# A change to a kernel

A Trainium2 kernel in raw Bass. Each change is traced through the code before it is run; then its result is given, and at the end why.

## The inputs

From the reference program:

~~~python
D_MODEL = 1024
BATCH = 1
SEQ = 256
DEPTH = 1
GRID_W = 64
CTX_LEN = 256
HEAD_DIM = 64
A_HEADS = 4
A_KV_HEADS = 2
A_WIDTH = A_HEADS * HEAD_DIM
A_KV_WIDTH = A_KV_HEADS * HEAD_DIM
HY_WIDTH = 256
HY_ORDER = 2
HY_IN = (HY_ORDER + 1) * HY_WIDTH
HY_BANDS = 16
HY_EMB_DIM = 1 + 2 * HY_BANDS
HY_HIDDEN = 64
HY_FILTER_CH = 2 * HY_ORDER * HY_WIDTH
HY_FAST_DECAY = 0.3
HY_SLOW_DECAY = 1.5
HY_TARGET = 1e-2
D_HEADS = 4
D_VALUE_DIM = 2 * HEAD_DIM
D_WIDTH = D_HEADS * D_VALUE_DIM
D_QK_WIDTH = D_HEADS * 2 * HEAD_DIM
MIX_WIDTH = A_WIDTH + HY_WIDTH + D_WIDTH
IN_SPLITS = (A_WIDTH, A_WIDTH + A_KV_WIDTH, A_WIDTH + 2 * A_KV_WIDTH, A_WIDTH + 2 * A_KV_WIDTH + HY_IN, A_WIDTH + 2 * A_KV_WIDTH + HY_IN + D_QK_WIDTH, A_WIDTH + 2 * A_KV_WIDTH + HY_IN + 2 * D_QK_WIDTH)
IN_WIDTH = A_WIDTH + 2 * A_KV_WIDTH + HY_IN + 2 * D_QK_WIDTH + D_WIDTH
D_FF = 2816
ROPE_THETA = 10000.0
Q_BLOCK = 128
EPS = 1e-6
DEPTH_2 = 2
HEAD_DIM_2 = D_MODEL // 16
SB_HEADS = 6
def setup_inputs(seed=0):
    out = dict(first_inputs(seed))
    for name, value in second_inputs(seed + 1).items():
        if name != "x":
            out[name + "_2"] = value
    return out
def setup_inputs(seed=0):
    import zlib
    import numpy as np
    out = dict(_drawn_inputs(seed))
    spreads = {}
    factors = {'norm1_g': 7.772,
     'norm2_g': 6.061,
     'qn_a': 8.0,
     'kn_a': 8.0,
     'qn_d': 8.0,
     'kn_d': 8.0,
     'lam_q1': 7.451,
     'lam_k1': 8.0,
     'lam_q2': 7.361,
     'lam_k2': 8.0,
     'hy_conv_b': 4.648,
     'hy_fb3': 5.408,
     'hy_freq': 8.0,
     'g_out': 6.52,
     'ffn_conv_b': 8.0,
     'sb_qn_g_2': 8.0,
     'sb_kn_g_2': 8.0,
     'ml_conv_b_2': 4.542,
     'ml_i_b_2': 64.0,
     'sg_vn_g_2': 64.0,
     'sg_b_2': 64.0,
     'out_g_2': 14.049,
     'norm2_g_2': 28.017}
    for name, (base, spread) in spreads.items():
        noise = np.random.default_rng([zlib.crc32(name.encode()), seed]).standard_normal(out[name].shape)
        drawn = base * np.exp(spread * noise) if base else spread * noise
        out[name] = jnp.asarray(drawn.astype(out[name].dtype))
    for name, factor in factors.items():
        out[name] = (out[name] * factor).astype(out[name].dtype)
    return out
~~~

## The kernel

This version passes the check below. Parts that the changes do not touch are left out, as marked.

~~~python
import math
from contextlib import ExitStack
import numpy as np
import concourse.bass as bass
from concourse import mybir
ALU = mybir.AluOpType
ACT = mybir.ActivationFunctionType
F32 = mybir.dt.float32
U32 = mybir.dt.uint32
AX = mybir.AxisListType
P = 128
D = 1024
KC = D // P
T = 256
TB = T // P
HD = 64
EPS = 1e-6
QK_HEADS = 4 + 8 + 2 + 8
A_COLS = QK_HEADS * HD
X_COLS = A_COLS + 128 + 512
Q_COLS = 768
C_COLS = X_COLS - Q_COLS
C_HEADS = 10
IN_TILES = [(0, 384), (384, 384), (768, 512), (1280, 512), (1792, 256)]
HY = 256
FF = 2816
FC = FF // P
MODS_BEFORE_ATTENTION = 7
LAM_INIT = 0.8 - 0.6 * math.exp(-0.3 * 0)
LAYERS = 2
SBH = 6
MLH = 6
Z_TILES = [(0, 384), (384, 384), (768, 384), (1152, 384), (1536, 396), (1932, 512)]
Z_COLS = 2444
SBV0, MLV0, MLO0, IF0, SG0 = 768, 1152, 1536, 1920, 1932
IN2 = Z_COLS + 768
PH = 8
NK = 128
TOPK = 16
EXPERTS = NK * NK
# ... lines 41 to 50 stand in the diff
BATCH = 4
GBATCHES = TD // BATCH
# ... lines 53 to 62 stand in the diff
    return min(GBATCHES, max(0, -(-(m - FIRST_GATED) * GBATCHES // slots)))
def pairs_before(n):
    return next(m for m in range(PAIRS_U + 1) if gated_before(m) > n)
C1 = {}
_at = 0
for _name, _n in [("bmod", 48), ("n1g", 8), ("n2g", 8), ("hcw", 18), ("hcb", 6), ("gout", 8),
                  ("fcw", 66), ("fcb", 22), ("fb1", 1), ("fb2", 1), ("freq", 1)]:
    C1[_name] = _at
    _at += _n
C1_COLS = _at
C2 = {}
_at = 0
for _name, _n in [("n1g", 8), ("n2g", 8), ("mcw", 24), ("mcb", 6), ("outg", 8), ("qg", 1), ("kg", 1),
                  ("sgb", 4), ("ifb", 12), ("vng", 256)]:
    C2[_name] = _at
    _at += _n
C2_COLS = _at
class Jobs:
    def __init__(self, full, free):
        self.full, self.free = full, free
        self.where = {}
        self.restart()
    def restart(self):
        self.used = [0] * len(self.full)
    def place(self, name, bank):
# ... lines 88 to 90 left out
        bank, n = self.where[name]
        eng.wait_ge(self.full[bank], n + 1)
    def wait_read(self, eng, name):
        bank, n = self.where[name]
        eng.wait_ge(self.free[bank], n + 1)
# ... lines 96 to 106 left out
def build(nc, ins, out):
    ctx = ExitStack()
    with ctx:
# ... lines 110 to 116 left out
        jobs = Jobs(psum_full, psum_free)
        XT = sb("XT", [P, KC, T])
        HT = sb("HT", [P, KC, T])
        arena = sb("arena", [P, ARENA])
        WR = arena[:, 0:WSLOTS * WSIZE].rearrange("p (n c) -> p n c", n=WSLOTS)
        SQF = arena[:, WSLOTS * WSIZE:MAIN]
# ... lines 123 to 136 left out
        small = sb("small", [P, 2 * ROWS])
# ... lines 138 to 210 left out
        a_at[0] = wa_at + 2 * (SELECT_AFTER + 2) * TD
# ... lines 212 to 216 left out
        EQ = take(4, 256)
        PROD = take(4, 256)
        BA, BB, BP, BV, BI, BJ, GATE = (take(TB * NSEL) for _ in range(7))
        assert a_at[0] <= wa_at + XTILES * TD
        a_at[0] = wa_at + XTILES * TD
        GR = [SQF[:, n * D:(n + 1) * D] for n in range(4)] + [take(D) for _ in range(RING - 4)]
        XNS = take(D)
        oh_at = a_at[0]
        OH = take(4, BATCH, P)
        SELT = take(3, TD)
        KEYS = view(oh_at, 16 * NK)
        YP = view(oh_at, D)
        EG, ACTV = (small[:, n * ROWS:(n + 1) * ROWS] for n in range(2))
        GG = CP2[:, C2["vng"]:C2["vng"] + ROWS]
        steps_act, steps_dve = sem("steps_act"), sem("steps_dve")
        weights_in = [sem(f"weights_in{i}") for i in range(WSLOTS)]
        S1 = {n: sem(n) for n in (
            "consts_in", "x_in", "ctx_in", "silu_exp", "y_done", "filters_in", "params_in", "gain_in",
            "silu_c_ready", "x_squared", "ctx_squared", "sq_rooted", "normed", "h_ready", "sine_in",
            "sine_out", "filter_abs", "filter_norm", "lam_dots", "lam_exps", "heads_squared", "heads_mean",
            "heads_rooted", "heads_ready", "score_max", "probs_mixed", "yf_ready", "y_squared", "y_mean",
            "y_rooted", "y_ready", "conv_a", "gelu_a", "gated")}
        S2 = {n: sem(n) for n in (
            "layer_params_in", "keys_in", "gate_in", "sb_wexp", "y2_done", "l_squared", "l_rooted",
# ... lines 241 to 247 stand in the diff
        rows_used = sem("rows_used")
        at_rest, cleared, tick, out_written = sem("at_rest"), sem("cleared"), sem("tick"), sem("out_written")
        def s(name):
            return S1[name] if name in S1 else S2[name]
        ctx.enter_context(nc.allow_non_contiguous_dma("layouts"))
        block = ctx.enter_context(nc.Block())
        loads = []
        ITEMS = [("A", b, h) for b in range(TB) for h in range(4)] + \
                [("D", b, h) for b in range(TB) for h in range(4)]
        LF = GA[:, 0:2, 0:MLH]
        GATE_A = GA[:, 2:4, 0:MLH]
        QA = view(one_end, TB * 2, 2 * HD)
        STAT = view(one_end + 512, 4, 24)
        def mod_rows(t):
            return SQF[:, 3072 + (t % 2) * 512:3584 + (t % 2) * 512] if t >= MODS_BEFORE_ATTENTION else \
                view(kt_at + A_COLS, 1024)[:, (t % 2) * 512:(t % 2 + 1) * 512]
        def item_parts(i):
            kind, b, h = ITEMS[i]
            return [(HD * (h // 2), h % 2, 0)] if kind == "A" else [(HD * j, 2 + h, 1 + h) for j in range(2)]
        def exps_before(i):
            return sum(len(item_parts(n)) for n in range(i))
        def mixes_before(i):
            return sum(ITEMS[n][0] == "D" for n in range(i))
        def bc(ap, *shape):
# ... lines 272 to 277 left out
        def _(pe):
# ... lines 279 to 281 left out
            def begin(name, banks=range(8)):
                bank = banks[turn.get(tuple(banks), 0) % len(banks)]
                turn[tuple(banks)] = turn.get(tuple(banks), 0) + 1
# ... lines 285 to 299 left out
            def layer_weights(name, c0, width):
                return weights(lambda layer: ins[name][bass.ds(layer * P, P), c0:c0 + width], width)
# ... lines 302 to 310 left out
            def channel_job(name, w, rhs, cols, banks=range(8), ready=None):
                ps = begin(name, banks)
# ... lines 313 to 318 left out
            def token_job(name, w, lhs, b, c0, width, ready=None, banks=range(8)):
                ps = begin(name, banks)
# ... lines 321 to 326 left out
            def transposes(name, parts, rows=P, banks=range(8)):
                ps = begin(name, banks)
                for j, part in enumerate(parts):
                    last = pe.transpose(ps[0:rows, j * P:(j + 1) * P], part, IDENT)
                end(last, name)
# ... lines 332 to 394 left out
            for t, (c0, width) in enumerate(IN_TILES):
# ... lines 396 to 401 left out
                for b in range(TB):
                    if b == TB - 1:
                        used_up.append(tile)
                    token_job(f"zx{t}{b}", w, HT, b, 0, width)
# ... lines 406 to 411 left out
            for t in range(2):
# ... lines 413 to 415 left out
                for j in range(3):
                    if j == 2:
                        used_up.append(tile)
                    channel_job(f"hy{3 * t + j}", w, HT, [j * P])
# ... lines 420 to 515 left out
            for t in range(2):
# ... lines 517 to 521 left out
                for j in range(2):
                    if j == 1:
                        used_up.append(tile)
                    channel_job(f"wo{2 * t + j}", w, HT, [j * 256, j * 256 + P])
# ... lines 526 to 531 left out
            def up(f):
                tile, w = weights(ins["w_up"][f], WSIZE)
                w = w.rearrange("p (k n) -> p k n", k=KC)
                channel_job(f"fa{f}", w, HT, [0, P], range(4), (s("h_ready"), 2) if f == 0 else None)
                used_up.append(tile)
                channel_job(f"fv{f}", w, HT, [2 * P, 3 * P], range(4))
# ... lines 538 to 558 left out
            with pe.Fori(0, LAYERS) as layer:
                pe.sem_inc(at_rest, 1)
                pe.wait_ge(cleared, layer + 1)
                pe.sem_inc(tick, 1)
# ... lines 563 to 566 left out
                def token_tile(t, between=lambda: None):
# ... lines 568 to 570 left out
                    for b in range(TB):
# ... lines 572 to 574 left out
                        token_job(f"z{t}{b}", w, HT, b, 0, width, (s("l_normed"), 0) if (t, b) == (4, 0) else None,
                                  (6, 7) if (t, b) == (2, 1) else range(8))
                token_tile(4)
                for t in range(2):
                    tile, w = layer_weights("w_in_2", KC * (Z_COLS + 384 * t), KC * 384)
                    w = w.rearrange("p (k n) -> p k n", k=KC)
                    for j in range(3):
                        if j == 2:
                            used_up.append(tile)
                        channel_job(f"mq{3 * t + j}", w, HT, [j * P])
# ... lines 585 to 672 left out
                for g in range(4):
                    if g % 2 == 0:
                        pe.wait_ge(s("y2_ready"), g // 2 + 1)
                    transposes(f"y2t{g}", [Y2[:, b, (2 * g + j) * P:(2 * g + j + 1) * P]
                                           for j in range(2) for b in range(TB)])
                for t in range(2):
                    tile, w = layer_weights("w_out_2", t * WSIZE, WSIZE)
                    w = w.rearrange("p (k n) -> p k n", k=KC)
                    if t == 0:
                        for g in range(4):
                            jobs.wait_read(pe, f"y2t{g}")
                    for j in range(2):
                        if j == 1:
                            used_up.append(tile)
                        channel_job(f"lo{2 * t + j}", w, HT, [j * 256, j * 256 + P])
                square_sums("ls2", 0, (s("l_squared"), 4))
                pe.wait_ge(s("keys_in"), 16)
                def sub_scores(t, b):
                    jobs.wait_read(pe, f"pq{2 * t + 1}")
                    name = f"sc{b}{t}"
                    ps = begin(name)
                    for j in range(4):
                        last = mm(ps[:, j * NK:(j + 1) * NK], QP[:, 4 * t + j, b * P:(b + 1) * P],
                                  KEYS[:, (4 * t + j) * NK:(4 * t + j + 1) * NK], True, True)
                    end(last, name)
                for t in range(4):
                    tile, w = layer_weights("peer_wq_2", t * WSIZE, WSIZE)
                    w = w.rearrange("p (k n) -> p k n", k=KC)
                    for j in range(2):
                        if j == 1:
                            used_up.append(tile)
                        channel_job(f"pq{2 * t + j}", w, HT, [j * 256, j * 256 + P],
# ... lines 705 to 710 stand in the diff
                    tile, w = weights(lambda layer: ins["peer_ut_2"][bass.ds(layer * (XQ * P) + q * P, P), :], WSIZE)
                    w = w.rearrange("p (k n) -> p k n", k=KC)
                    for a in range(2):
                        if a == 1:
                            used_up.append(tile)
                        ps = begin(f"u{2 * q + a}", LOWER)
                        for x in range(2):
                            c = (2 * a + x) * P
                            for k in range(KC):
                                last = mm(ps[:, x * TD:(x + 1) * TD], w[:, k, c:c + P], HT[:, k, ROW_TOKENS:T],
                                          k == 0, k == KC - 1)
                        end(last, f"u{2 * q + a}")
                        if 2 * q + a == SELECT_AFTER:
                            selections()
                        for n in range(gated_before(2 * q + a), gated_before(2 * q + a + 1)):
                            gate_tiles(n)
                def selections():
                    pe.wait_ge(s("gate_ready"), 1)
                    for b in range(TB):
                        own = slice(b * NSEL, (b + 1) * NSEL)
                        transposes(f"sel{b}", [x[:, own] for x in (BI, BJ, GATE)], banks=UPPER)
                def gate_tiles(n):
                    pe.wait_ge(s("onehot"), n + 1)
                    if n >= len(UPPER):
                        pe.wait_ge(s("g_stored"), n - len(UPPER) + 1)
                    ps = begin(f"g{n}", UPPER)
                    for x in range(BATCH):
                        last = mm(ps[:, x * P:(x + 1) * P], OH[:, 2 * (n % 2) + 1, x, :], OH[:, 2 * (n % 2), x, :], True, True)
                    end(last, f"g{n}")
                def expert_values(q):
                    tile, w = weights(lambda layer: ins["peer_v_2"].rearrange("l e d -> (l e) d")[
                        bass.ds(layer * EXPERTS + q * (4 * P), 4 * P), :].rearrange("(a j) d -> j a d", a=4), WSIZE)
                    w = w.rearrange("p (a d) -> p a d", a=4)
                    for a in range(4):
                        i = 4 * q + a
                        if i % 2 == 0 and gated_before(i // 2):
                            jobs.wait_read(pe, f"u{i // 2}")
                        for m in range(KC):
                            last = mm(psum[4 + m // 2][:, (m % 2) * T + ROW_TOKENS:(m % 2 + 1) * T], w[:, a, m * P:(m + 1) * P],
                                      WA[:, i, :], i == 0 and m % 2 == 0, False)
                    last.then_inc(s("v_used"), 1)
                    tile["last"] = (s("v_used"), q + 1)
                def row_values():
                    pe.wait_ge(s("yp_ready"), 1)
                    for m in range(KC):
                        c = (m % 2) * T
                        last = mm(psum[4 + m // 2][:, c:c + ROW_TOKENS], YP[0:ROW_TOKENS, m * P:(m + 1) * P],
# ... lines 758 to 766 stand in the diff
                for n, bank in enumerate(UPPER):
                    jobs.place(f"y{n}", bank)
                    pe.wait_ge(psum_free[bank], jobs.where[f"y{n}"][1])
                for q in range(XQ):
                    expert_values(q)
                row_values()
                jobs.wait_full(pe, "y3")
            pe.wait_ge(s("x_done"), 1)
            for g in range(4):
                transposes(f"xo{g}", [XT[:, 2 * g + j, b * P:(b + 1) * P] for b in range(TB) for j in range(2)])
        @block.scalar
        def _(act):
            steps = Steps(act, steps_act)
            def root(name, ap, waits):
                steps(act.activation(small[:, 255:256], ONES[:, 0:1], ACT.Sqrt))
                waits()
                act.activation(ap, ap, ACT.Sqrt).then_inc(s(name), 1)
            def copy_out(name, dst, src):
                jobs.wait_full(act, name)
                act.activation(dst, src, ACT.Copy).then_inc(psum_free[jobs.where[name][0]], 1)
            def bank(name):
                return psum[jobs.where[name][0]]
            def free(name):
                return psum_free[jobs.where[name][0]]
            act.wait_ge(s("x_in"), 16)
# ... lines 792 to 801 left out
            def modulation_row(t):
# ... lines 803 to 805 left out
                act.activation(mod_rows(t), bank(f"modr{t}")[:, :], ACT.Copy).then_inc(free(f"modr{t}"), 1)
# ... lines 807 to 814 left out
            def filter_spectra():
                for part in range(2):
                    for fb in range(TB):
                        copy_out(f"kf{part}{fb}", KF[:, part, fb, :], bank(f"kf{part}{fb}")[:, :])
# ... lines 819 to 844 left out
            shifted(0, HT, 0)
            shifted(1, HC, 0)
            for t, (c0, width) in enumerate(IN_TILES):
                for b in range(TB):
                    copy_out(f"zx{t}{b}", ZX[:, b, c0:c0 + width], bank(f"zx{t}{b}")[:, 0:width])
# ... lines 850 to 857 left out
            for g in range(3):
                jobs.wait_full(act, f"ut{g}")
                act.activation(U[:, :, g * 256:(g + 1) * 256],
                               bank(f"ut{g}")[:, :].rearrange("p (b c) -> p b c", b=TB),
                               ACT.Copy).then_inc(free(f"ut{g}"), 1)
            for g in range(3):
                copy_out(f"qt{g}", QT[:, 2 * g:2 * g + 2, :],
                         bank(f"qt{g}")[:, :].rearrange("p (a t) -> p a t", a=2))
            for g in range(5):
                copy_out(f"kt{g}", KT[:, g, :], bank(f"kt{g}")[:, :])
            def exponentials(i):
                if i >= 2:
                    jobs.wait_full(act, f"pt{i - 2}")
                for j in range(len(item_parts(i))):
                    e = exps_before(i) + j
                    act.wait_ge(s("score_max"), e + 1)
                    act.activation(PR[:, 2 * (i % 2) + j, :], bank(f"s{i}_{j}")[:, :], ACT.Exp, scale=HD ** -0.5,
                                   bias=STAT[:, 1, e:e + 1], accum_out=STAT[:, 2, e:e + 1]
                                   ).then_inc(free(f"s{i}_{j}"), 1)
            exponentials(0)
            for i in range(len(ITEMS)):
# ... lines 879 to 882 left out
                copy_out(f"pt{i}", PT[:, i % 2, :], bank(f"pt{i}")[:, :])
# ... lines 884 to 889 left out
            def scaled_out(name, dst, g, col):
                jobs.wait_full(act, name)
                for j in range(2):
                    last = act.activation(dst[:, 2 * g + j, :], bank(name)[:, j * T:(j + 1) * T], ACT.Copy,
                                          scale=col(2 * g + j))
                last.then_inc(free(name), 1)
            for g in range(4):
                scaled_out(f"yt{g}", HT, g, lambda c: CP[:, C1["gout"] + c:C1["gout"] + c + 1])
# ... lines 898 to 902 left out
            shifted(2, HT, 24)
# ... lines 904 to 908 left out
            with act.Fori(0, LAYERS) as layer:
                act.sem_inc(at_rest, 1)
                act.wait_ge(cleared, layer + 1)
                act.sem_inc(tick, 1)
# ... lines 913 to 916 left out
                def z_out(t, blocks=range(TB)):
                    c0, width = Z_TILES[t]
                    for b in blocks:
                        copy_out(f"z{t}{b}", Z[:, b, c0:c0 + width], bank(f"z{t}{b}")[:, 0:width])
# ... lines 921 to 955 left out
                for g in range(3):
                    name = f"sqk{g}"
                    jobs.wait_full(act, name)
                    for j in range(2):
                        c = C2["qg"] if 2 * g + j < 3 else C2["kg"]
                        last = act.activation(QK2[:, 2 * g + j, :], bank(name)[:, j * T:(j + 1) * T], ACT.Copy,
# ... lines 962 to 975 left out
                for h in range(MLH):
                    copy_out(f"mo{h}", MB[:, :, h * 65:(h + 1) * 65],
                             bank(f"mo{h}")[:, 0:130].rearrange("p (b d) -> p b d", b=TB))
                y2_squares = SQF[:, 0:2048].rearrange("p (b c) -> p b c", b=TB)
                for h in range(SBH + 2):
# ... lines 981 to 983 left out
                    if h == 3:
                        act.wait_ge(s("y2_done"), 1)
                        act.activation(y2_squares[:, :, 384:D], Y2[:, :, 384:D], ACT.Square
                                       ).then_inc(s("y2_squared"), 1)
                    if h >= 2:
                        copy_out(f"so{h - 2}", Y2[:, :, (h - 2) * HD:(h - 1) * HD],
                                 bank(f"so{h - 2}")[:, 0:P].rearrange("p (b d) -> p b d", b=TB))
                for h in range(SBH):
                    jobs.wait_read(act, f"so{h}")
                act.activation(y2_squares[:, :, 0:384], Y2[:, :, 0:384], ACT.Square).then_inc(s("y2_squared"), 1)
                root("y2_rooted", small[:, 40:72], lambda: act.wait_ge(s("y2_mean"), 1))
                for g in range(4):
                    scaled_out(f"y2t{g}", HT, g, lambda c: CP2[:, C2["outg"] + c:C2["outg"] + c + 1])
                act.dma_start(KEYS, ins["peer_keys_2"][bass.ds(layer * P, P), :]).then_inc(s("keys_in"), 16)
                for g in range(4):
                    jobs.wait_read(act, f"lo{g}")
                    squares(g)
                root("l_rooted", rstd[:, 0, :], lambda: jobs.wait_read(act, "ls2"))
                def sub_scores(t, b):
                    copy_out(f"sc{b}{t}", SC[:, b, t * 512:(t + 1) * 512], bank(f"sc{b}{t}")[:, :])
                for t in range(4):
                    for j in range(2):
                        m = 2 * t + j
                        copy_out(f"pq{m}", QP[:, 2 * m:2 * m + 2, :],
# ... lines 1008 to 1017 stand in the diff
                    ps = bank(f"u{m}")[:, 0:2 * TD].rearrange("p (i t) -> p i t", i=2)
                    done = gated_before(m) * BATCH
                    jobs.wait_full(act, f"u{m}")
                    if done:
                        last = act.activation(ps[:, :, 0:done], ps[:, :, 0:done], ACT.Gelu_apprx_tanh)
                    if done < TD:
                        last = act.activation(WA[:, 2 * m:2 * m + 2, done:TD], ps[:, :, done:TD],
                                              ACT.Gelu_apprx_tanh)
                    last.then_inc(s("acts_in") if done else free(f"u{m}"), 1)
                def gate_onehots(n):
                    act.wait_ge(s("onehot_raw"), n + 1)
                    for x in range(BATCH):
                        at = n * BATCH + x
                        rows = OH[:, 2 * (n % 2), x, :]
                        last = act.activation(rows, rows, ACT.Copy, scale=SELT[:, 2, at:at + 1])
                    last.then_inc(s("onehot"), 1)
                def gates_out(n):
                    jobs.wait_full(act, f"g{n}")
                    i = 2 * pairs_before(n)
                    act.activation(
# ... lines 1038 to 1048 stand in the diff
                    if m == SELECT_AFTER + 1:
                        for b in range(TB):
                            own = slice(max(ROW_TOKENS - b * P, 0), P)
                            at = max(b * P - ROW_TOKENS, 0)
                            copy_out(f"sel{b}", SELT[:, :, at:at + own.stop - own.start],
                                     bank(f"sel{b}")[:, 0:3 * P].rearrange("p (a t) -> p a t", a=3)[:, :, own])
                        gate_onehots(0)
                        gate_onehots(1)
                        act.wait_ge(s("gate_kept"), 1)
                    for n in range(gated_before(m), gated_before(m + 1)):
                        gates_out(n)
                        if n + 2 < GBATCHES:
                            gate_onehots(n + 2)
                for h in range(PH):
                    row_activations(h)
                act.wait_ge(s("row_acts"), PH)
            for g in range(4):
                copy_out(f"xo{g}", Y2[:, :, g * 256:(g + 1) * 256],
                         bank(f"xo{g}")[:, :].rearrange("p (b c) -> p b c", b=TB))
        @block.vector
        def _(dve):
            steps = Steps(dve, steps_dve)
            def bank(name):
                return psum[jobs.where[name][0]]
            def free(name):
# ... lines 1074 to 1165 left out
            normed_stream(0, HT, XT, 0, 0)
# ... lines 1167 to 1304 left out
            dve.sem_inc(s("y_done"), 1)
# ... lines 1306 to 1332 left out
            normed_stream(2, HT, XT, 0, 2)
            def conv_gate(f):
# ... lines 1335 to 1349 left out
                dve.sem_inc(s("conv_a"), 1)
            def gate(f):
# ... lines 1352 to 1356 left out
                dve.sem_inc(free(f"fv{f}"), 1)
# ... lines 1358 to 1370 left out
            with dve.Fori(0, LAYERS) as layer:
                dve.sem_inc(at_rest, 1)
                dve.wait_ge(cleared, layer + 1)
                dve.sem_inc(tick, 1)
                steps.n = 0
                def slot_uses(j):
                    return len(range(j, 2 * ROWS, RING)) * 16
                def layer_norm(n, gain):
# ... lines 1379 to 1381 left out
                    for k in range(KC):
                        dve.scalar_tensor_tensor(HT[:, k, :], XT[:, k, :], col2(gain, k), rstd[:, 0, :],
# ... lines 1384 to 1407 left out
                dve.sem_inc(s("ml_conv"), 1)
# ... lines 1409 to 1452 left out
                dve.sem_inc(s("ml_d"), 1)
# ... lines 1454 to 1506 left out
                def gating_outputs():
# ... lines 1508 to 1516 left out
                    dve.sem_inc(s("y2_done"), 1)
# ... lines 1518 to 1537 left out
                dve.wait_ge(s("y2_rooted"), 1)
                steps(dve.reciprocal(small[:, 40:72], small[:, 40:72]))
                for half in range(2):
                    part = slice(8 * half, 8 * half + 8)
                    dve.tensor_tensor(y[:, :, part, :], y[:, :, part, :], bc(st[:, :, part].unsqueeze(3), P, TB, 8, HD),
                                      ALU.mult).then_inc(s("y2_ready"), 1)
# ... lines 1544 to 1552 left out
                def top16(lists):
                    done = [0] * len(lists)
                    for r in range(2):
                        for what in ("max", "index", "replace")[:3 - r]:
                            for n, (values, vout, iout) in enumerate(lists):
# ... lines 1558 to 1562 left out
                                elif what == "index":
# ... lines 1564 to 1569 left out
                def choose(b, t):
                    jobs.wait_read(dve, f"sc{b}{t}")
                    top16([(SC[:, b, n * NK:(n + 1) * NK], SV[:, b, n * TOPK:(n + 1) * TOPK],
                            SI[:, b, n * TOPK:(n + 1) * TOPK]) for n in range(4 * t, 4 * t + 4)])
                    wide = (P, 2, TOPK, TOPK)
                    at = b * NSEL + t * 2 * TOPK
                    own, subs = slice(at, at + 2 * TOPK), slice(t * 4 * TOPK, (t + 1) * 4 * TOPK)
                    h0 = 2 * (t % 2)
                    sv, sif = (x[:, b, subs].rearrange("p (h c k) -> p h c k", c=2, k=TOPK) for x in (SV, SIF))
                    steps.later(dve.tensor_copy(SIF[:, b, subs], SI[:, b, subs].bitcast(U32)))
                    steps(dve.tensor_tensor(
                        CAND[:, h0:h0 + 2, :].rearrange("p h (a b) -> p h a b", a=TOPK),
                        bc(sv[:, :, 0, :].unsqueeze(3), *wide), bc(sv[:, :, 1, :].unsqueeze(2), *wide), ALU.add))
                    top16([(CAND[:, h0 + h, :], BV[:, at + h * TOPK:at + (h + 1) * TOPK],
                            BP[:, at + h * TOPK:at + (h + 1) * TOPK]) for h in range(2)])
# ... lines 1585 to 1587 left out
                    steps(dve.tensor_scalar(ranks[1].bitcast(U32), BP[:, own].bitcast(U32), 15, None,
                                            ALU.bitwise_and))
                    steps.later(dve.tensor_copy(ranks[0], ranks[0].bitcast(U32)))
                    steps(dve.tensor_copy(ranks[1], ranks[1].bitcast(U32)))
                    eqs, prods = ([x[:, 2 * n:2 * n + 2, :].rearrange("p h (k a) -> p h k a", k=TOPK)
                                   for n in range(2)] for x in (EQ, PROD))
                    found = [steps.later(dve.tensor_tensor(
                        eq, bc(rank.rearrange("p (h k) -> p h k", k=TOPK).unsqueeze(3), *wide),
                        bc(IOTA[:, 0:TOPK].unsqueeze(1).unsqueeze(1), *wide), ALU.is_equal)) for eq, rank in zip(eqs, ranks)]
                    picked = []
                    for half in range(2):
                        steps.wait(found[half])
                        picked.append(steps.later(dve.tensor_tensor(
                            prods[half], eqs[half], bc(sif[:, :, half, :].unsqueeze(2), *wide), ALU.mult)))
                    for half in range(2):
                        steps.wait(picked[half])
                        done = steps.later(dve.tensor_reduce(
                            numbers[half].rearrange("p (h k) -> p h k", k=TOPK), prods[half], AX.X, ALU.add))
                    steps.wait(done)
                    if b == 0:
                        steps(dve.scalar_tensor_tensor(BA[:, own], BI[:, own], float(NK), BJ[:, own],
                                                       ALU.mult, ALU.add))
                        steps(dve.tensor_scalar(BA[:, own], BA[:, own], base[:, 0:1], None, ALU.add))
                        dve.tensor_copy(EG[:, own].bitcast(U32), BA[:, own]).then_inc(s("idx_ready"), 1)
                def row_dots(first, count):
# ... lines 1613 to 1619 stand in the diff
                        dve.tensor_tensor_reduce(out=rows, in0=rows, in1=XNS[0:ROW_TOKENS, :], scale=1.0,
                                                 scalar=0.0, op0=ALU.mult, op1=ALU.add,
                                                 accum_out=ACTV[0:ROW_TOKENS, n:n + 1]).then_inc(rows_used, 1)
                def onehots(n):
                    if n >= 2:
                        jobs.wait_full(dve, f"g{n - 2}")
                    at = n * BATCH
                    dve.tensor_tensor(OH[:, 2 * (n % 2):2 * (n % 2) + 2, :, :],
                                      bc(SELT[:, 0:2, at:at + BATCH].unsqueeze(3), P, 2, BATCH, P),
                                      bc(IOTA.unsqueeze(1).unsqueeze(1), P, 2, BATCH, P), ALU.is_equal
                                      ).then_inc(s("onehot_raw"), 1)
                def gate_first(n):
                    dve.wait_ge(s("g_stored"), n + 1)
                    m = pairs_before(n)
                    if gated_before(m - 1):
                        dve.wait_ge(s("acts_in"), m - 1 - FIRST_GATED)
                    else:
                        jobs.wait_read(dve, f"u{m - 1}")
                    ps = reading(f"g{n}")
                    w = WA[:, 0:2 * m, n * BATCH:(n + 1) * BATCH].rearrange("p i t -> p t i")
                    dve.tensor_tensor(
                        w, ps[:, :].rearrange("p (x i) -> p x i", x=BATCH)[:, :, 0:2 * m], w, ALU.mult
                        ).then_inc(free(f"g{n}"), 1)
                def gate_second(m):
                    done = gated_before(m) * BATCH
                    dve.wait_ge(s("acts_in"), m - FIRST_GATED)
                    dve.wait_ge(s("g_stored"), gated_before(m))
                    ps = reading(f"u{m}")[:, 0:2 * TD].rearrange("p (i t) -> p i t", i=2)
                    w = WA[:, 2 * m:2 * m + 2, 0:done]
                    dve.tensor_tensor(w, ps[:, :, 0:done], w, ALU.mult).then_inc(free(f"u{m}"), 1)
                def row_sums(first, count):
                    for n in range(first, first + count):
                        m = ROWS + n
                        j = m % RING
                        y, w, rows = YP[0:ROW_TOKENS, :], ACTV[0:ROW_TOKENS, n:n + 1], GR[j][0:ROW_TOKENS, :]
                        dve.wait_ge(gathered[j], layer * slot_uses(j) + (m // RING + 1) * 16)
                        if n == 0:
# ... lines 1657 to 1676 stand in the diff
                dve.tensor_tensor(gt, gt, bc(BP[:, 0:PAIRS].unsqueeze(2), P, PAIRS, TOPK), ALU.mult
# ... lines 1678 to 1684 stand in the diff
                onehots(1)
                dots = DOTS_BEFORE
                for m in range(FIRST_GATED, PAIRS_U):
                    if gated_before(m):
                        gate_second(m)
                    for n in range(gated_before(m), gated_before(m + 1)):
                        gate_first(n)
                        if n + 2 < GBATCHES:
                            onehots(n + 2)
                        if n == GBATCHES - 1:
                            for last in range(GBATCHES - 4, GBATCHES):
                                jobs.wait_read(dve, f"g{last}")
                            dve.sem_inc(s("w_first"), 1)
                    upto = min(ROWS, DOTS_BEFORE + (m + 1 - FIRST_GATED) * DOTS_NUM // 2)
                    row_dots(dots, upto - dots)
                    dots = upto
                row_dots(dots, ROWS - dots)
                dve.wait_ge(s("gate_kept"), 1)
                jobs.wait_full(dve, f"g{GBATCHES - 1}")
                for h in range(PH):
                    own = ACTV[0:ROW_TOKENS, h * TOPK:(h + 1) * TOPK]
                    dve.wait_ge(s("row_acts"), h + 1)
                    steps(dve.tensor_tensor(own, own, GG[0:ROW_TOKENS, h * TOPK:(h + 1) * TOPK], ALU.mult))
                    row_sums(h * TOPK, TOPK)
                dve.sem_inc(s("yp_ready"), 1)
                for g in range(4):
                    ps = reading(f"y{g}")
                    x = XT[:, 2 * g:2 * g + 2, :]
                    dve.tensor_tensor(x, ps[:, :].rearrange("p (a t) -> p a t", a=2), x, ALU.add
                                      ).then_inc(free(f"y{g}"), 1)
                for g in range(4):
                    jobs.wait_read(dve, f"y{g}")
            dve.sem_inc(s("x_done"), 1)
        @block.gpsimd
# ... lines 1719 to 1724 stand in the diff
                for q in resets:
                    pool.sem_clear(q)
                pool.sem_inc(cleared, 1)
                def gathers(table, first, count):
                    rows = ins[table].rearrange("l e d -> (l e) d")
# ... lines 1730 to 1744 stand in the diff
            def load(dst, src, name):
                sp.dma_start(dst, src).then_inc(s(name), 16)
            def stream(tile, before, src):
                n = tile["n"]
                if n >= WSLOTS:
                    sp.wait_ge(*before["last"])
                dst = WR[:, n % WSLOTS, 0:tile["width"]]
                if len(src.shape) == 3:
                    dst = dst.rearrange("p (a d) -> p a d", a=src.shape[1])
                sp.dma_start(dst, src).then_inc(weights_in[n % WSLOTS], 16)
            one = [t for t in loads if not callable(t["src"])]
            two = [t for t in loads if callable(t["src"])]
            load(XT[:, :, :], ins["x"], "x_in")
            load(CS[:, :, :], ins["c"], "params_in")
            load(CP[:, :], ins["cols_1"], "params_in")
            load(RP[:, :], ins["rows_1"], "params_in")
            load(KON[:, :], ins["consts"], "consts_in")
            load(CT[:, :, :], ins["ctx"], "ctx_in")
            load(FW1[0:33, :], ins["hy_fw1"], "filters_in")
            load(FW2[0:64, :], ins["hy_fw2"], "filters_in")
            load(FW3[0:65, :], ins["hy_fw3"], "filters_in")
            load(DECAY[:, :, :], ins["decay"], "filters_in")
            load(DFT[:, :, :, :], ins["dft"], "filters_in")
            for n, tile in enumerate(one):
# ... lines 1769 to 1771 left out
            with sp.Fori(0, LAYERS) as layer:
                sp.sem_inc(at_rest, 1)
                sp.wait_ge(cleared, layer + 1)
                sp.sem_inc(tick, 1)
                load(CP2[:, :], ins["cols_2"][bass.ds(layer * P, P), :], "layer_params_in")
                load(WS.rearrange("p g t -> p (g t)"), ins["sg_w_2"][bass.ds(layer * P, P), :], "layer_params_in")
                for n, tile in enumerate(two):
                    stream(tile, two[n - WSLOTS], tile["src"](layer))
# ... lines 1780 to 1825 left out
def kernel(**inputs):
# ... lines 1827 to 1840 left out
    rows = cat([a["lam_q1"][0], a["lam_k1"][0], a["lam_q2"][0], a["lam_k2"][0], a["hy_bias"][0].reshape(-1)])
# ... lines 1842 to 1856 left out
    arrays = {
        "x": channel(a["x"]), "ctx": channel(a["ctx"]),
        "c": np.ascontiguousarray(np.stack([a["c"][0], a["c_ctx"]]).reshape(2, KC, P).transpose(2, 1, 0)),
        "cols_1": np.ascontiguousarray(cols_1), "rows_1": every(rows), "gains_1": every(gains),
# ... lines 1861 to 1873 left out
        "peer_u_2": a["peer_u_2"], "peer_v_2": a["peer_v_2"],
        "peer_ut_2": a["peer_u_2"].reshape(LAYERS, XQ, 4 * P, KC, P).transpose(0, 1, 4, 3, 2).reshape(-1, WSIZE),
# ... lines 1876 to 1878 left out
    ins = {k: nc.dram_tensor(f"in_{k}", v.shape, mybir.dt.from_np(v.dtype), kind="ExternalInput").ap()
# ... lines 1880 to 1884 left out
~~~

## The check

Each version is built for the chip and then run in the instruction-level simulator with its race detector on. The run must end, and the outputs must be finite and agree with the reference within bounds. A version can fail by a data race, a semaphore race, a deadlock, NaN or inf, wrong values, a read of memory that it has not written, or a refusal by the build. The simulator fills memory that was never written with NaN and refuses most reads of bytes that still belong to an earlier tile.

## Change 1, to the kernel above

~~~diff
--- before.py
+++ after.py
@@ -41,10 +41,11 @@
 NSEL = PH * TOPK
 WSLOTS = 3
 WSIZE = 4096
-ROW_TOKENS = 96
+ROW_TOKENS = 104
 TD = T - ROW_TOKENS
 ROWS = NSEL
-RING = 9
+RING = 10
+VALUE_LEAD = 8
 XTILES = EXPERTS // P
 XQ = XTILES // 4
 HALF = XTILES // 2
@@ -53,10 +54,10 @@
 ARENA = 46204
 MAIN = WSLOTS * WSIZE + 4096
 PAIRS_U = XTILES // 2
-FIRST_GATED = 27
-CHOICE_DOTS = 5
-DOTS_BEFORE, DOTS_NUM = 39, 4
-EXP_AFTER, SELECT_AFTER = 22, 24
+FIRST_GATED = 23
+POOL_ROWS, SUM_LAG = 24, 2
+DOTS_BEFORE, DOTS_NUM = 33, 4
+EXP_AFTER, SELECT_AFTER = 16, 20
 LOWER, UPPER = (0, 1, 2, 3), (4, 5, 6, 7)
 def gated_before(m):
     slots = PAIRS_U - 2 - FIRST_GATED
@@ -241,7 +242,7 @@
             "l_normed", "sbk_squared", "sbk_mean", "sbk_rooted", "sbk_ready", "sb_exp", "sb_spm", "sb_w",
             "ml_conv", "ml_exp", "ml_ready", "gate_ln", "gate_lf", "gate_a", "m_ready", "ml_d0", "ml_d",
             "ml_w", "ml_p", "expm", "sg_squared", "sg_v", "o_exp", "ws_masked", "y2_squared", "y2_mean",
-            "y2_rooted", "y2_ready", "best_sub", "best_exp", "idx_ready", "onehot_raw", "gate_ready", "gate_kept",
+            "y2_rooted", "y2_ready", "best_sub", "best_exp", "idx_ready", "row_product", "row_summed", "onehot_raw", "gate_ready", "gate_kept",
             "onehot", "g_stored", "w_first", "acts_in", "v_used", "row_acts", "yp_ready",
             "x_done")}
         gathered = [sem(f"gathered{j}") for j in range(RING)]
@@ -705,6 +706,10 @@
                                     ready=(s("l_normed"), KC) if t == 0 and j == 0 else None)
                         if t:
                             sub_scores(t - 1, j)
+                    if t == 1:
+                        for half in range(2):
+                            transposes(f"xn{half}", [HT[:, 4 * half + j, 0:ROW_TOKENS] for j in range(4)],
+                                       rows=ROW_TOKENS)
                 sub_scores(3, 0)
                 sub_scores(3, 1)
                 def expert_scores(q):
@@ -758,9 +763,6 @@
                                   IDENT[0:ROW_TOKENS, 0:ROW_TOKENS], False, True)
                         if m % 2 == 1:
                             end(last, f"y{m // 2}")
-                for half in range(2):
-                    transposes(f"xn{half}", [HT[:, 4 * half + j, 0:ROW_TOKENS] for j in range(4)], rows=ROW_TOKENS,
-                               banks=UPPER)
                 for q in range(XQ):
                     expert_scores(q)
                 pe.wait_ge(s("w_first"), 1)
@@ -1008,10 +1010,16 @@
                                  bank(f"pq{m}")[:, :].rearrange("p (a t) -> p a t", a=2))
                         if t:
                             sub_scores(t - 1, j)
+                    if t == 1:
+                        for half in range(2):
+                            copy_out(f"xn{half}", XNS[0:ROW_TOKENS, half * 512:(half + 1) * 512],
+                                     bank(f"xn{half}")[0:ROW_TOKENS, :])
                 sub_scores(3, 0)
                 sub_scores(3, 1)
                 def row_activations(h):
-                    act.wait_ge(rows_used, (h + 1) * TOPK)
+                    act.wait_ge(s("row_summed"), min((h + 1) * TOPK, POOL_ROWS))
+                    if (h + 1) * TOPK > POOL_ROWS:
+                        act.wait_ge(rows_used, (h + 1) * TOPK - POOL_ROWS)
                     own = ACTV[0:ROW_TOKENS, h * TOPK:(h + 1) * TOPK]
                     act.activation(own, own, ACT.Gelu_apprx_tanh).then_inc(s("row_acts"), 1)
                 def expert_activations(m):
@@ -1038,11 +1046,15 @@
                         WA[:, i:XTILES, n * BATCH:(n + 1) * BATCH].rearrange("p i t -> p t i"),
                         bank(f"g{n}")[:, :].rearrange("p (x i) -> p x i", x=BATCH)[:, :, i:XTILES], ACT.Copy
                         ).then_inc(s("g_stored"), 1)
-                for half in range(2):
-                    copy_out(f"xn{half}", XNS[0:ROW_TOKENS, half * 512:(half + 1) * 512],
-                             bank(f"xn{half}")[0:ROW_TOKENS, :])
+                def row_sum(n):
+                    rows = GR[n % RING][0:ROW_TOKENS, :]
+                    act.wait_ge(s("row_product"), n + 1)
+                    act.activation(rows, rows, ACT.Copy, accum_out=ACTV[0:ROW_TOKENS, n:n + 1]
+                                   ).then_inc(s("row_summed"), 1)
                 for m in range(PAIRS_U):
                     expert_activations(m)
+                    if 0 <= m - SUM_LAG < POOL_ROWS:
+                        row_sum(m - SUM_LAG)
                     if m == EXP_AFTER:
                         act.wait_ge(s("best_sub"), 1)
                         act.activation(GATE, GATE, ACT.Exp).then_inc(s("best_exp"), 1)
@@ -1613,7 +1625,7 @@
                     for n in range(first, first + count):
                         j = n % RING
                         rows = GR[j][0:ROW_TOKENS, :]
-                        if n == 0:
+                        if n == POOL_ROWS:
                             for half in range(2):
                                 jobs.wait_read(dve, f"xn{half}")
                         dve.wait_ge(gathered[j], layer * slot_uses(j) + (n // RING + 1) * 16)
@@ -1657,20 +1669,16 @@
                             dve.tensor_scalar(y, rows, w, None, ALU.mult).then_inc(rows_used, 1)
                         else:
                             dve.scalar_tensor_tensor(y, rows, w, y, ALU.mult, ALU.add).then_inc(rows_used, 1)
-                        dve.wait_ge(rows_used, m + 1)
-                choice_dots = 0
+                        dve.wait_ge(rows_used, m + 1 - POOL_ROWS)
                 for b in range(TB):
                     for t in range(4):
                         choose(b, t)
-                        if (b, t) != (0, 0):
-                            row_dots(choice_dots, CHOICE_DOTS)
-                            choice_dots += CHOICE_DOTS
                 bv = BV.rearrange("p (h k) -> p h k", k=TOPK)
                 gt = GATE.rearrange("p (h k) -> p h k", k=TOPK)
                 dve.tensor_tensor(gt, bv, bc(bv[:, :, 0:1], P, PAIRS, TOPK), ALU.subtract
                                   ).then_inc(s("best_sub"), 1)
                 steps(dve.tensor_scalar(base[:, :], base[:, :], float(EXPERTS), None, ALU.add))
-                row_dots(choice_dots, 2)
+                row_dots(POOL_ROWS, 2)
                 dve.wait_ge(s("best_exp"), 1)
                 steps(dve.tensor_reduce(BP[:, 0:PAIRS], gt, AX.X, ALU.add))
                 steps(dve.reciprocal(BP[:, 0:PAIRS], BP[:, 0:PAIRS]))
@@ -1678,7 +1686,7 @@
                                   ).then_inc(s("gate_ready"), 1)
                 dve.wait_ge(s("gate_ready"), 1)
                 dve.tensor_copy(GG, GATE[:, 0:NSEL]).then_inc(s("gate_kept"), 1)
-                row_dots(choice_dots + 2, DOTS_BEFORE - choice_dots - 2)
+                row_dots(POOL_ROWS + 2, DOTS_BEFORE - POOL_ROWS - 2)
                 for b in range(TB):
                     jobs.wait_read(dve, f"sel{b}")
                 onehots(0)
@@ -1719,6 +1727,8 @@
         def _(pool):
             resets = psum_full + psum_free + weights_in + [steps_act, steps_dve] + \
                 list(S2.values()) + [rows_used]
+            def slot_uses(j):
+                return len(range(j, 2 * ROWS, RING)) * 16
             with pool.Fori(0, LAYERS) as layer:
                 pool.wait_ge(at_rest, layer * 4 + 4)
                 pool.sem_inc(tick, 1)
@@ -1730,15 +1740,33 @@
                     for m in range(first, first + count):
                         n = m % ROWS
                         j = m % RING
-                        if m >= RING:
-                            pool.wait_ge(rows_used, m - RING + 1)
+                        if RING <= m < RING + POOL_ROWS:
+                            pool.wait_ge(s("row_summed"), m - RING + 1)
+                        elif m >= RING:
+                            pool.wait_ge(rows_used, m - RING - POOL_ROWS + 1)
                         if m < ROWS and m % (2 * TOPK) == 0:
                             pool.wait_ge(s("idx_ready"), m // (2 * TOPK) + 1)
+                        if m >= ROWS + VALUE_LEAD:
+                            pool.wait_ge(s("v_used"), (m - ROWS - VALUE_LEAD) // (ROWS // XQ) + 1)
                         pool.indirect_dma_start(
                             out=GR[j][0:ROW_TOKENS, :], out_offset=None, in_=rows,
                             in_offset=bass.IndirectOffsetOnAxis(
                                 ap=EG[0:ROW_TOKENS, n:n + 1].bitcast(U32), axis=0)).then_inc(gathered[j], 16)
-                gathers("peer_u_2", 0, ROWS)
+                def row_product(n):
+                    j = n % RING
+                    rows = GR[j][0:ROW_TOKENS, :]
+                    pool.wait_ge(gathered[j], layer * slot_uses(j) + (n // RING + 1) * 16)
+                    pool.sem_inc(tick, 1)
+                    pool.tensor_tensor(rows, rows, XNS[0:ROW_TOKENS, :], ALU.mult).then_inc(s("row_product"), 1)
+                gathers("peer_u_2", 0, RING)
+                for half in range(2):
+                    jobs.wait_read(pool, f"xn{half}")
+                pool.sem_inc(tick, 1)
+                for n in range(POOL_ROWS):
+                    row_product(n)
+                    if n >= 2:
+                        gathers("peer_u_2", RING + n - 2, 1)
+                gathers("peer_u_2", RING + POOL_ROWS - 2, ROWS - RING - POOL_ROWS + 2)
                 gathers("peer_v_2", ROWS, ROWS)
         @block.sync
         def _(sp):
~~~

### Trace

1. Hunks, in order.
- Constants: `ROW_TOKENS` 96 to 104 (`TD` 160 to 152), `RING` 9 to 10, new `POOL_ROWS, SUM_LAG = 24, 2` and `VALUE_LEAD`, `FIRST_GATED` 23, `DOTS_BEFORE` 33, `EXP_AFTER` 16, `SELECT_AFTER` 20.
- Semaphores `row_product` and `row_summed` join `S2`.
- PE: the `xn` transposes move to t == 1 of the query loop, over all banks; the old copy before the expert scores goes.
- ACT: the `xn` copies move likewise; `row_activations` waits on `row_summed` and `rows_used`; `row_sum` is new, called at pair m for row m-2.
- DVE: dots inside the choices vanish; dots start at row 24; counts of `rows_used` shift by 24.
- Pool: new `slot_uses`, new waits in `gathers`, new `row_product`, gathers interleaved with products.

2. Space. With `TD` = 152, `WA` takes 128 * 152 = 19456 floats against 20480, saving 1024. One more ring row `take(D)` costs 1024. `SELT` saves 3 * 8 = 24. The net is 24 floats less. The choice buffers start at `2 * (SELECT_AFTER + 2) * TD` = 44 * 152 = 6688, leaving 12768 floats before the assertion against 20480 - 52 * 160 = 12160 before. Space closes.

3. Batches and shapes. `GBATCHES` = 152 / 4 = 38, with 64 - 2 - 23 = 39 slots. `gated_before(23)` = 0, `gated_before(24)` = ceil(38/39) = 1, `gated_before(62)` = 38. So `pairs_before(0)` = 24, and the first gated pair is 24; `gate_second(24)` waits `acts_in` 1, which ACT's pair 24 supplies. `SELT` copies: b = 0 takes columns 104 to 127 to 0 to 23, b = 1 takes 128 to 24 to 151. The counts close.

4. Moved `xn`. PE and ACT both place it after t == 1's `pq` and `sc` jobs, so their order agrees. `HT` is normed by then, since the first `pq` job waits for `l_normed` from KC + 1 up to 2 * KC. `XNS` has its own `take(D)`, apart from the `OH`/`KEYS`/`YP` alias. Pool reads it after `jobs.wait_read(pool, f"xn{half}")`, and DVE waits again at `if n == POOL_ROWS`. Both readers close.

5. New operands. `pool.tensor_tensor(rows, rows, XNS...)` has SBUF operands only, on 104 partitions from 0. The Trainium skill's GPSIMD page forbids PSUM there, and none is used. Its output goes to ACT behind `row_product`, attached to the instruction. ACT's `accum_out` writes `ACTV` in SBUF. Each gather's data is awaited by the full 16 per slot. Legal.

6. Ring counts. Gather m in 10 to 33 waits `row_summed` >= m - 9, its slot's previous row m - 10. Gather 34 waits `rows_used` >= 1, the dot of row 24. Gather 127 waits 94, row 117's dot. Row sum m waits m + 1 - 24 after its own increment: m = 128 asks 105, as 104 dots plus one give. Pool sequence: gathers 0 to 9, then product n followed by gather n + 8 for n from 2: n = 2 gives 10, n = 23 gives 31, and the tail covers 32 to 127. No row is missed or repeated.

7. Value gathers. Gather 136 asks `v_used` >= 1, gather 255 asks 119 // 4 + 1 = 30, and 32 come. `expert_values` does not itself wait on a value row; `row_values` follows it. Closes.

8. Does ACT's pace feed the gathers DVE needs? First, up to `gate_ready`. PE ends u20, then `selections()` waits `gate_ready`. DVE runs `row_dots(POOL_ROWS, 2)`, rows 24 and 25, before it. Gather 25 is at n = 17 and asks `row_summed` >= 16, that is row 15, summed at pair m = 17. ACT's pair 17 needs u17, which PE issues before its block; at m = 16 ACT waits `best_sub`, signalled before those dots. `row_product` 16 precedes gather 25 on Pool. So `gate_ready` arrives.

9. Next stretch. DVE signals `gate_kept`, then runs `row_dots(POOL_ROWS + 2, DOTS_BEFORE - POOL_ROWS - 2)`, which is `row_dots(26, 7)`: rows 26 to 32. Only after it come the `sel` waits and `onehots(0)`. Which row sums are available to ACT meanwhile?
At m = 21, ACT runs `expert_activations(21)`, then `row_sum(19)`, making `row_summed` 20. Then `if m == SELECT_AFTER + 1` holds: it copies `sel0` and `sel1` (PE has issued them) and calls `gate_onehots(0)`, whose first line is `act.wait_ge(s("onehot_raw"), n + 1)`, asking 1.
The only printed increment of `onehot_raw` is in DVE's `onehots`, and `onehots(0)` stands behind row 32's dot.

10. Can DVE reach it? With `row_summed` = 20, Pool passes gather 29 (29 - 9 = 20). At n = 22 it does `row_product(22)`, then gather 30, which waits `row_summed` >= 21. That count needs `row_sum(20)`, which ACT issues at m = 22, after the m = 21 block.
DVE handles rows 26 to 29. For row 30, j = 0, it waits `gathered[0]` >= (30 // 10 + 1) * 16 = 64 in layer 0. Slot 0 has been filled by rows 0, 10 and 20 only: 48. The wait cannot pass.

11. Does anything break the ring? The cycle is ACT at `onehot_raw` 1, DVE at `gathered[0]` 64, Pool at `row_summed` 21, ACT again. `row_sum` has one call site, in the pair loop, and ACT's stream is in program order. No other increment of `row_summed` is printed, and Pool's other gathers queue behind gather 30. Rows 31 and 32 would need 22 and 23 sums, at pairs 23 and 24, equally behind the block. Speed has no part: the values come from program order. PE goes on with pairs 21 onward until the LOWER banks are full, then waits for ACT too.

12. Weighing. Space, shapes, aliases, ring reuse and operand legality close in steps 2 to 7. The ring in steps 9 to 11 is certain on every schedule in layer 0, before any output. The seven dots placed before the first one-hots ask for rows through 32, whereas ACT has summed only 20 Pool rows when it stops for those one-hots. The forecast is a deadlock with ACT, DVE and Pool waiting on each other.

Verdict before the run: it deadlocks (chance of passing: 3 in 100).

### Result

The version deadlocked.

~~~text
DeadlockException: Deadlock detected!
simulate(): machine quiescent with 19 timeline(s) still parked — deadlock:
  core 0 I-10806: parked on SemWait { wait: SyncWait { sync_type: semaphore, id: 101, ant_name: Some("psum_full1"), wait_mode: sem_ge_imm, wait_value: Some(17), wait_reg: None }, receive_overhead_ns: 0 }
  core 0 I-2676: parked on SemWait { wait: SyncWait { sync_type: semaphore, id: 198, ant_name: Some("onehot"), wait_mode: sem_ge_imm, wait_value: Some(1), wait_reg: None }, receive_overhead_ns: 12 }
  core 0 I-5428: parked on SemWait { wait: SyncWait { sync_type: semaphore, id: 195, ant_name: Some("onehot_raw"), wait_mode: sem_ge_imm, wait_value: Some(1), wait_reg: None }, receive_overhead_ns: 8 }
[cut]
~~~

## Trying a fix

Steps 9 to 11 found this: `onehot_raw` 1 is ACT's `gate_onehots(0)`, `onehot` 1 is PE's `gate_tiles(0)`; the message is cut before DVE. A repair must keep dots before `onehots(0)` within 20 sums, so through row 29. `DOTS_BEFORE` sets that without moving the selection.

~~~diff
--- before.py
+++ after.py
@@ -57,5 +57,5 @@
 FIRST_GATED = 23
 POOL_ROWS, SUM_LAG = 24, 2
-DOTS_BEFORE, DOTS_NUM = 33, 4
+DOTS_BEFORE, DOTS_NUM = 30, 4
 EXP_AFTER, SELECT_AFTER = 16, 20
 LOWER, UPPER = (0, 1, 2, 3), (4, 5, 6, 7)
~~~

Rows 26 to 29 precede `onehots(0)`; gather 29 asks 20 sums, which ACT has. Rows 30 and 31 follow DVE's pair 23 and need sums from ACT's pairs 22 and 23. Rows 32 and 33 follow pair 24 and need those of pairs 24 and 25, both reachable, since `onehots(2)` and `onehots(3)` precede the dots. The final call takes rows 112 to 127. Aliases in left-out lines remain a risk for the earlier `XNS` write and the moved choice buffers. Chance of passing: 77 in 100.

The patched version passed the check.

The run confirms that with 20 sums before ACT's stop, dots through row 29 pass; it was not made on a chip. It cures the cycle. "A repair must keep dots before `onehots(0)` within 20 sums" is too strict: `SUM_LAG` 1 would give 21. Given up: rows 30 to 32 as early dots; the last `row_dots` call takes 16 rows against 13. Rows 30 and 31 could also stand right behind `onehots(1)`, but row 32 could not: gather 32 asks 23 sums, the 23rd is issued at ACT's pair 24, and ACT's pair 23 first waits in `gate_onehots(2)` for `onehots(2)`, which DVE issues inside the loop that follows.

## Why change 1 failed

The rule comes from program order: a count whose increments stand behind a blocking wait in one engine cannot feed the engine that has to end that wait, ahead of the instruction that ends it. In the kernel before the change, the reuse of a ring slot waited only on `rows_used`, incremented by DVE itself, so ACT released no ring slot. A chip would hang as well: the Trainium skill's page on debugging hangs names unsatisfiable semaphore waits as a cause (not run).

The trace in hindsight. The forecast was right, and by the real cause. Steps 9 and 10 decided it, and their counts hold.

Step 11 is false where it says "PE goes on with pairs 21 onward until the LOWER banks are full". PE issues u21, u22 and u23, then stops in `gate_tiles(0)`, since `gated_before(24)` is 1. ACT has read u21, so only u22 and u23, two of the four banks, hold unread results.

The failing run's message shows ACT's and PE's stops. It names no engine for `psum_full1` 17, and the DVE and Pool waits are not in the printed part, so that half rests on the code. The patched version, which changes only `DOTS_BEFORE`, passed, in agreement with it.

To carry over. When part of a ring's release moves to another engine, count the releases that engine issues before each of its blocking waits, and compare them with the releases needed to refill the ring for the rows that the signaller of that wait must consume first.
